# A change to a kernel

A Trainium2 kernel in raw Bass. Each change is traced through the code before it is run; then its result is given, and at the end why.

## The inputs

From the reference program:

~~~python
D_MODEL = 1024
BATCH = 1
SEQ = 256
DEPTH = 2
CHUNK = 64
Q_BLOCK = 128
N_A_LAYERS = DEPTH // 2
MLA_HEADS = 8
QK_NOPE = 128
QK_ROPE = 64
V_HEAD = 128
Q_LORA = 384
KV_LORA = 256
ROPE_BASE = 10000.0
SB_HEADS = 8
SB_HEAD = 128
D_FF = 2816
N_EXPERTS = 8
TOP_K = 2
D_FF_EXPERT = 2816
EPS = 1e-6
kernel_name = "yoco_mla_stickbreaking_moe_trunk"
_drawn_inputs = setup_inputs
def setup_inputs(seed: int = 0) -> dict:
    key = jax.random.key(seed)
    keys = iter(jax.random.split(key, 64))
    f32 = jnp.float32
    def w(shape, fan_in):
        return jax.random.normal(next(keys), shape, f32) * (fan_in ** -0.5)
    def g(n):
        return 1.0 + 0.01 * jax.random.normal(next(keys), (n,), f32)
    d = {}
    d["x"] = jax.random.normal(next(keys), (BATCH, SEQ, D_MODEL), f32)
    offsets = jax.random.randint(next(keys), (BATCH, 1), 0, 4096, dtype=jnp.int32)
    d["positions"] = offsets + jnp.arange(SEQ, dtype=jnp.int32)[None, :]
    def add_mla(i):
        d[f"attn_norm_{i}"] = g(D_MODEL)
        d[f"mla_w_down_{i}"] = w((D_MODEL, Q_LORA + KV_LORA + QK_ROPE), D_MODEL)
        d[f"mla_q_norm_{i}"] = g(Q_LORA)
        d[f"mla_w_uq_{i}"] = w((Q_LORA, MLA_HEADS * (QK_NOPE + QK_ROPE)), Q_LORA)
        d[f"mla_kv_norm_{i}"] = g(KV_LORA)
        d[f"mla_w_ukv_{i}"] = w((KV_LORA, MLA_HEADS * (QK_NOPE + V_HEAD)), KV_LORA)
        d[f"mla_w_o_{i}"] = w((MLA_HEADS * V_HEAD, D_MODEL), MLA_HEADS * V_HEAD)
    def add_sb(i):
        d[f"attn_norm_{i}"] = g(D_MODEL)
        d[f"sb_w_q_{i}"] = w((D_MODEL, SB_HEADS * SB_HEAD), D_MODEL)
        d[f"sb_w_o_{i}"] = w((SB_HEADS * SB_HEAD, D_MODEL), SB_HEADS * SB_HEAD)
    def add_dense(i):
        d[f"ffn_norm_{i}"] = g(D_MODEL)
        d[f"ffn_w_gate_up_{i}"] = w((D_MODEL, 2 * D_FF), D_MODEL)
        d[f"ffn_w_down_{i}"] = w((D_FF, D_MODEL), D_FF)
    def add_moe(i):
        d[f"ffn_norm_{i}"] = g(D_MODEL)
        d[f"moe_router_{i}"] = w((D_MODEL, N_EXPERTS), D_MODEL)
        d[f"moe_w_gate_up_{i}"] = w((N_EXPERTS, D_MODEL, 2 * D_FF_EXPERT), D_MODEL)
        d[f"moe_w_down_{i}"] = w((N_EXPERTS, D_FF_EXPERT, D_MODEL), D_FF_EXPERT)
    add_mla(0); add_dense(0)
    add_mla(1); add_moe(1)
    d["kv_shared_norm"] = g(D_MODEL)
    d["kv_shared_w"] = w((D_MODEL, 2 * SB_HEADS * SB_HEAD), D_MODEL)
    add_sb(2); add_dense(2)
    add_sb(3); add_moe(3)
    d["final_norm"] = g(D_MODEL)
    return d
def setup_inputs(seed=0):
    import zlib
    import numpy as np
    out = dict(_drawn_inputs(seed))
    spreads = {}
    factors = {'attn_norm_0': 3.372,
     'mla_q_norm_0': 8.0,
     'mla_kv_norm_0': 8.0,
     'ffn_norm_0': 3.881,
     'attn_norm_1': 8.0,
     'ffn_norm_1': 4.006,
     'kv_shared_norm': 7.728,
     'final_norm': 5.741}
    for name, (base, spread) in spreads.items():
        noise = np.random.default_rng([zlib.crc32(name.encode()), seed]).standard_normal(out[name].shape)
        drawn = base * np.exp(spread * noise) if base else spread * noise
        out[name] = __import__('jax').numpy.asarray(drawn.astype(out[name].dtype))
    for name, factor in factors.items():
        out[name] = (out[name] * factor).astype(out[name].dtype)
    return out
~~~

## The kernel

This version passes the check below. Parts that the changes do not touch are left out, as marked.

~~~python
import numpy as np
from contextlib import ExitStack
import concourse.bass as bass
from concourse import mybir
F32 = mybir.dt.float32
F32R = mybir.dt.float32r
I32 = mybir.dt.int32
ALU = mybir.AluOpType
ACT = mybir.ActivationFunctionType
AX = mybir.AxisListType.X
P = 128
SEQ, D = 256, 1024
TC = SEQ // P
KD = D // P
HEADS = 8
Q_LORA, KV_LORA, ROPE = 384, 256, 64
DOWN = Q_LORA + KV_LORA + ROPE
QH = P + ROPE
CC = (Q_LORA + KV_LORA) // P
FF = 2816
N_EXP = 8
CHUNK = 64
EPS = 1e-6
MLA_SCALE = float(QH) ** -0.5
SB_SCALE = float(P) ** -0.5
NEG = -1e30
RAW = 11
RING = 6
HALF = 1024
GW = 256
NG = FF // GW
FU = 3 * NG
FH = 2 * FU
FC = FF // P
H_DOWN, H_UQ, H_UKV, H_WO = 0, 8, 14, 18
H_FFN = 26
GA = 6
H_FFN_B = H_FFN + 6 * GA
H_SBK = H_FFN + FH
H_SBQ, H_SBV, H_SBO = H_SBK + 8, H_SBK + 16, H_SBK + 24
H_MOE = H_SBK + 32
U_MOE = H_MOE // 2
AHEAD = (RING + 4 + 1) // 2
assert H_MOE % 2 == 0 and FU % RAW == 0 and FH % RING == 0
ITEMS = 12
G_ATTN0, G_Q, G_KV, G_FFN0, G_KVSH, G_ATTN1, G_FFN1, G_ALL = 0, 8, 11, 13, 21, 29, 37, 45
def half_width(h):
    return DOWN if h < H_UQ else 4 * QH if h < H_UKV else HALF
def gain_of(h):
    for first, last, g, chunks in ((H_DOWN, H_UQ, G_ATTN0, KD), (H_UQ, H_UKV, G_Q, 3), (H_UKV, H_WO, G_KV, 2),
                                   (H_SBK, H_SBQ, G_KVSH, KD), (H_SBQ, H_SBV, G_ATTN1, KD), (H_SBV, H_SBO, G_KVSH, KD)):
        if first <= h < last:
            return g + (h - first) % chunks
    return None
def build(nc, t, out):
    with ExitStack() as ctx:
        def sb(name, shape, dt=F32):
            return ctx.enter_context(nc.sbuf_tensor(name, shape, dt))
        def sem(name):
            return ctx.enter_context(nc.semaphore(name))
# ... lines 61 to 69 left out
        before = sb("before", [P, P])
# ... lines 71 to 77 left out
        rb = sb("rb", [P, SEQ])
        ident_r = sb("ident_r", [P, P], F32R)
        hide_r = sb("hide_r", [P, P], F32R)
        one = sb("one", [P, 1])
        table_scratch = sb("table_scratch", [P, 1])
        router = sb("router", [P, KD, N_EXP])
        pm_tab = sb("pm_tab", [P, ITEMS, 2, TC])
        g_tab = sb("g_tab", [P, ITEMS, TC])
        item_expert = sb("item_expert", [P, ITEMS], I32)
        n_items_i = sb("n_items_i", [P, 1], I32)
        pm = sb("pm", [P, 2, TC])
        gt = sb("gt", [P, TC])
        def over(*specs):
            with ExitStack() as e:
                return [e.enter_context(nc.sbuf_tensor(n, s, d)) for n, s, d in specs]
        kT, qT, v, qrT, krT, chi, clo = over(
            ("kT", [P, HEADS, SEQ], F32), ("qT", [P, HEADS, SEQ], F32), ("v", [P, TC, D], F32),
            ("qrT", [P, 4, SEQ], F32), ("krT", [P, SEQ], F32),
            ("chi", [P, CC, SEQ], F32R), ("clo", [P, CC, SEQ], F32R))
        squares_out_0, cn, _, rot, rt, kr, _, prob, probT, hide, grow = over(
            ("squares_out_0", [P, TC, D], F32), ("cn", [P, TC, Q_LORA + KV_LORA], F32), ("gap0", [P, 768], F32),
            ("rot", [P, TC, HEADS, ROPE], F32), ("rt", [P, 2, HEADS, ROPE // 2], F32),
            ("kr", [P, TC, 2 * ROPE], F32),
            ("gap1", [P, 5 * SEQ + 256], F32), ("prob", [P, 2, 384], F32), ("probT", [P, 2, 384], F32),
            ("hide", [P, P], F32), ("grow", [P, P], F32))
        diag, = over(("diag", [P, TC, P], F32))
        _, ang, ang_k, cos, sin, invf, posi, posf, mx, nmx, rs, rr, css, cfac, qscale, half_mask = over(
            ("gap2", [P, 6 * 1024 + 1280 + 2560], F32), ("ang", [P, TC, 32], F32), ("ang_k", [P, TC, 32], F32),
            ("cos", [P, TC, 32], F32), ("sin", [P, TC, 32], F32), ("invf", [P, 32], F32),
            ("posi", [P, TC], I32), ("posf", [P, TC], F32),
            ("mx", [P, HEADS, 2], F32), ("nmx", [P, HEADS, 2], F32), ("rs", [P, HEADS, 2], F32),
            ("rr", [P, HEADS, 2], F32), ("css", [P, 2, TC], F32), ("cfac", [P, 2, TC], F32),
            ("qscale", [P, 2, TC], F32), ("half_mask", [P, 192], F32))
        hhi, hlo, xm, gu, sel, selT = over(
            ("hhi", [P, 2 * GA, SEQ], F32R), ("hlo", [P, 2 * GA, SEQ], F32R),
            ("xm", [P, TC, D], F32), ("gu", [P, 2, TC, GW], F32), ("sel", [P, TC, P], F32),
            ("selT", [P, SEQ], F32R))
        gbc = gu[:, :, :, :].rearrange("p a c g -> p (a c g)")
        ehi = hhi[:, :, :].rearrange("p c t -> p (c t)").rearrange("p (c t) -> p c t", t=P)
        elo = hlo[:, :, :].rearrange("p c t -> p (c t)").rearrange("p (c t) -> p c t", t=P)
        skT, sqT, sv, sp = over(
            ("skT", [P, HEADS, SEQ], F32), ("sqT", [P, HEADS, SEQ], F32), ("sv", [P, TC, D], F32),
            ("sp", [P, HEADS, 384], F32))
        lg, lg2, oh1, oh2, sc8, msk, gates, posn, ovf, csum, selr, prod, m1, m2, den, best, \
            rank, cnt, tf, xr = over(
                *[(f"rt_{n}", [P, TC, N_EXP], F32) for n in
                  ("lg", "lg2", "oh1", "oh2", "sc8", "msk", "gates", "posn")],
                ("rt_ovf", [P, N_EXP], F32), ("rt_csum", [P, N_EXP], F32), ("rt_selr", [P, 3, N_EXP], F32),
                ("rt_prod", [P, 3, N_EXP], F32), ("rt_m1", [P, TC], F32), ("rt_m2", [P, TC], F32),
                ("rt_den", [P, TC], F32), ("rt_best", [P, TC], F32), ("rt_rank", [P, N_EXP], F32),
                ("rt_cnt", [P, N_EXP], F32), ("rt_tf", [P, ITEMS], F32),
                ("xr", [P, KD, SEQ], F32))
        yout, yg = over(("yout", [P, TC, D], F32), ("yg", [P, TC, D], F32))
        ps = ctx.enter_context(nc.psum_tensor("ps", [P, 8, 512], F32))
        landed = [sem(f"landed{i}") for i in range(RAW)]
# ... lines 133 to 148 left out
        TRS = 4
# ... lines 150 to 178 left out
        def raw_half(hh):
            return raw[:, (hh // 2) % RAW, (hh % 2) * HALF:(hh % 2) * HALF + half_width(hh)]
        def w_hi(hh):
            return whi[:, hh % RING, :]
        def w_lo(hh):
            return wlo[:, hh % RING, :]
        def bank_gu(x, c, par):
            return par if x == 2 else 2 * par + c
        def bank_tr(x, par):
            return 2 + par if x == 2 else 4 + par
        def bank_out(x, c, n):
            return 4 + n if x == 2 else (6 + n if c == 0 else n)
        def parity(x, j):
            return (j + 1) % 2 if x == 1 else j % 2
        X_BANKS = [(0, 1, 2, 3), (4, 6, 5, 7), (0, 2, 1, 3), (0, 2, 1, 3)]
        LAST_TR = 5
        def first_group(x):
            return 1 if x == 2 else 0
        FFN = [(GA, 2, H_FFN), (NG - GA, 2, H_FFN_B), (NG, 1, H_MOE)]
        @block.sync
        def _(sp_eng):
            def slot_free(u, i=0):
                if u >= RAW:
                    sp_eng.wait_ge(lo_made, i * FH + 2 * (u - RAW) + 2)
            def load(u, halves, i=0):
                slot_free(u, i)
                for dst, src in halves:
                    sp_eng.dma_start(dst, src).then_inc(landed[u % RAW], 16)
            def rows(u, w, r, width=HALF):
                return [(raw[:, u % RAW, n * HALF:n * HALF + width], w[r + n * P:r + (n + 1) * P, :]) for n in range(2)]
            def square(u0, w):
                for n in range(4):
                    load(u0 + n, rows(u0 + n, w, 256 * n))
            def swiglu_unit(u, x_unit, w_gu, w_dn, i=0):
                if x_unit < 2 * NG:
                    j, q = x_unit // 2, x_unit % 2
                    src = w_gu.rearrange("(k p) f -> p k f", p=P)[:, 4 * q:4 * q + 4, :]
                    dst = raw[:, u % RAW, :].rearrange("p (k f) -> p k f", k=4)
                    load(u, [(dst[:, :, g * GW:(g + 1) * GW], src[:, :, g * FF + j * GW:g * FF + (j + 1) * GW])
                             for g in range(2)], i)
                else:
                    load(u, rows(u, w_dn, (x_unit - 2 * NG) * 256), i)
# ... lines 221 to 226 left out
            def gain_rows(names, row, ready):
                for name, n in names:
                    sp_eng.dma_start(grow[row:row + n, :], t[name].rearrange("(k c) -> k c", c=P)).then_inc(ready, 16)
                    row += n
# ... lines 231 to 234 left out
            for u in range(2, 4):
                load(u, rows(u, t["mla_w_down_0"], u * 256, DOWN))
            sp_eng.dma_start(posi[:, :], t["positions"].rearrange("a (c p) -> p (a c)", p=P),
                             allow_slow_non_contiguous=True).then_inc(pos_in, 16)
            sp_eng.dma_start(router[:, :, :], t["moe_router_1"].rearrange("(k p) e -> p k e", p=P)).then_inc(pos_in, 16)
            for hh0, w, ks, cols in ((H_UQ, t["mla_w_uq_0"], 3, 4 * QH), (H_UKV, t["mla_w_ukv_0"], 2, HALF)):
# ... lines 241 to 253 left out
            def expert(e):
                return (t["moe_w_gate_up_1"][bass.ds(e, 1), :, :].rearrange("a k f -> (a k) f"),
                        t["moe_w_down_1"][bass.ds(e, 1), :, :].rearrange("a k f -> (a k) f"))
            def item_loads(i, now):
                for n in range(AHEAD, FU):
                    swiglu_unit(U_MOE + n, n, *now, i=i)
            def first_loads(i, following):
                for n in range(AHEAD):
                    swiglu_unit(U_MOE + FU + n, n, *following, i=i)
# ... lines 263 to 280 left out
            for c in range(TC):
                sp_eng.wait_ge(y_ready[c], 1)
                sp_eng.dma_start(out[0, c * P:(c + 1) * P, :], yout[:, c, :]).then_inc(stored, 16)
            sp_eng.wait_ge(stored, 16 * TC)
        @block.gpsimd
        def _(pool):
            n = [0]
            def step(ins):
                n[0] += 1
                ins.then_inc(pool_step, 1)
                pool.wait_ge(pool_step, n[0])
            step(nc.gpsimd.memset(ident[:, :], 0.0))
            nc.gpsimd.affine_select(out=ident[:, :], in_=ident[:, :], compare_op=ALU.not_equal, fill=1.0,
                                    base=0, pattern=[[-1, P]], channel_multiplier=1).then_inc(ident_ready, 1)
            inv = 1.0 / (10000.0 ** (np.arange(0, ROPE, 2, dtype=np.float64) / ROPE))
            for c in range(ROPE // 2):
                nc.gpsimd.memset(invf[:, c:c + 1], float(np.float32(inv[c])))
            nc.gpsimd.memset(minus_half[:, :], -0.5)
            nc.gpsimd.memset(one[:, :], 1.0)
            nc.gpsimd.memset(ones[:, :], 1.0)
            nc.gpsimd.memset(neg_ones[:, :], -1.0)
            nc.gpsimd.memset(half_mask[0:1, 0:64], 1.0)
            nc.gpsimd.memset(half_mask[0:1, 64:128], 0.0)
            nc.gpsimd.memset(half_mask[0:1, 128:192], NEG)
            nc.gpsimd.memset(hide[:, :], 0.0)
            step(nc.gpsimd.memset(before[:, :], 0.0))
            nc.gpsimd.affine_select(out=before[:, :], in_=before[:, :], compare_op=ALU.is_ge, fill=1.0,
                                    base=0, pattern=[[-1, P]], channel_multiplier=1)
            nc.gpsimd.affine_select(out=hide[:, :], in_=hide[:, :], compare_op=ALU.is_gt, fill=NEG,
                                    base=0, pattern=[[1, P]], channel_multiplier=-1)
            nc.gpsimd.affine_select(out=neg_from[:, :], in_=neg_ones[:, :], compare_op=ALU.is_ge, fill=0.0,
                                    base=0, pattern=[[-1, P]], channel_multiplier=1)
            nc.gpsimd.iota(iota[:, :], [[1, P]], base=0, channel_multiplier=0,
                           allow_small_or_imprecise_dtypes=True).then_inc(consts, 1)
            def norm(k):
                pool.wait_ge(ss_ready[k], 2)
                step(nc.gpsimd.tensor_scalar(ms[:, k, :], ss[:, k, :], 1.0 / D, EPS, ALU.mult, ALU.add))
                nc.gpsimd.tensor_tensor(rstd[:, k, :], ms[:, k, :], minus_half[:, 0:TC], ALU.pow).then_inc(rstd_ready[k], 1)
            norm(0)
            pool.wait_ge(rstd_ready[0], 1)
            pool.wait_ge(c_ss, 4)
            for m, width in ((0, Q_LORA), (1, KV_LORA)):
                step(nc.gpsimd.tensor_tensor(cfac[:, m, :], css[:, m, :], rstd[:, 0, :], ALU.mult))
                step(nc.gpsimd.tensor_tensor(cfac[:, m, :], cfac[:, m, :], rstd[:, 0, :], ALU.mult))
                step(nc.gpsimd.tensor_scalar(cfac[:, m, :], cfac[:, m, :], 1.0 / width, EPS, ALU.mult, ALU.add))
                step(nc.gpsimd.tensor_tensor(cfac[:, m, :], cfac[:, m, :], minus_half[:, 0:TC], ALU.pow))
                step(nc.gpsimd.tensor_tensor(cfac[:, m, :], cfac[:, m, :], rstd[:, 0, :], ALU.mult))
            nc.gpsimd.tensor_scalar(qscale[:, 1, :], cfac[:, 0, :], -MLA_SCALE, None, ALU.mult)
            nc.gpsimd.tensor_scalar(qscale[:, 0, :], cfac[:, 0, :], MLA_SCALE, None, ALU.mult).then_inc(cfac_ready, 1)
            for k in range(1, 5):
                norm(k)
        @block.scalar
        def _(act):
            steps = [0]
            def step(ins):
                steps[0] += 1
                ins.then_inc(act_step, 1)
                act.wait_ge(act_step, steps[0])
            def copy(o, i, scale=1.0):
                return nc.scalar.activation(o, i, ACT.Copy, scale=scale)
            def split_high(hh, i=0):
                u = hh // 2
                act.wait_ge(landed[u % RAW], i * (32 * FU // RAW) + 32 * (u // RAW + 1))
                if hh >= RING:
                    act.wait_ge(used, i * FH + hh - RING + 1)
                g = gain_of(hh)
                copy(w_hi(hh)[:, 0:half_width(hh)], raw_half(hh),
                     scale=1.0 if g is None else gcol[:, g:g + 1]).then_inc(hi_made, 1)
            def split_high_unit(hh, i=0):
                if gain_of(hh) is not None:
                    split_high(hh)
                    split_high(hh + 1)
                    return
                u = hh // 2
                act.wait_ge(landed[u % RAW], i * (32 * FU // RAW) + 32 * (u // RAW + 1))
                act.wait_ge(used, i * FH + hh - RING + 2)
                copy(whi[:, hh % RING:hh % RING + 2, :].rearrange("p a w -> p (a w)"), raw[:, u % RAW, :]).then_inc(hi_made, 2)
            def squares(n, c, junk):
                nc.scalar.activation(junk, h[:, c, :], ACT.Square, accum_out=ss[:, n, c:c + 1]).then_inc(ss_ready[n], 1)
            def x_high(n, gain=None, banks=range(4)):
                for b in banks:
                    act.wait_ge(x_tr[n], b + 1)
                    if gain is None:
                        copy(xhi[:, 2 * b:2 * b + 2, :], ps[:, X_BANKS[n][b], :].rearrange("p (a s) -> p a s", a=2)
                             ).then_inc(xhi_ready[n], 2)
                        continue
                    for k in (2 * b, 2 * b + 1):
                        copy(xhi[:, k, :], ps[:, X_BANKS[n][b], (k % 2) * SEQ:(k % 2 + 1) * SEQ],
                             scale=gcol[:, gain + k:gain + k + 1]).then_inc(xhi_ready[n], 1)
# ... lines 370 to 386 left out
            act.wait_ge(rc_ready, 2)
            nc.scalar.activation(sin[:, :, :], ang[:, :, :], ACT.Sin).then_inc(sin_ready, 1)
            nc.scalar.activation(cos[:, :, :], ang_k[:, :, :], ACT.Sin).then_inc(sin_ready, 1)
            for hh in range(11, 14):
                split_high(hh)
# ... lines 392 to 399 left out
            act.wait_ge(ckv_ready, 2)
            nc.scalar.activation(squares_out_0[:, 1, 0:Q_LORA], cn[:, 0, 0:Q_LORA], ACT.Square, accum_out=css[:, 0, 0:1]).then_inc(c_ss, 1)
            nc.scalar.activation(squares_out_0[:, 1, Q_LORA:Q_LORA + KV_LORA], cn[:, 0, Q_LORA:], ACT.Square,
                                 accum_out=css[:, 1, 0:1]).then_inc(c_ss, 1)
            nc.scalar.activation(table_scratch[:, :], one[:, :], ACT.Exp)
            def queries(b):
                copy(qT[:, 2 * b:2 * b + 2, :].rearrange("p a s -> p (a s)"), ps[:, b, :]).then_inc(qT_ready, 1)
# ... lines 407 to 425 left out
            def values(g):
                copy(v[:, 0, g * 512:(g + 1) * 512], ps[:, 4 + 2 * g, :], scale=cfac[:, 1, 0:1]).then_inc(v_ready[0], 1)
            act.wait_ge(cfac_ready, 1)
            act.wait_ge(used, H_UKV + 2)
# ... lines 430 to 434 left out
            def mla_exp(hd):
                act.wait_ge(max_done, hd + 1)
                if hd >= 2:
                    act.wait_ge(pt_done, hd - 1)
                for c, (a, b) in enumerate(((0, 128), (128, 384))):
                    nc.scalar.activation(prob[:, hd % 2, a:b], ps[:, hd % 3, a:b], ACT.Exp, bias=nmx[:, hd, c:c + 1],
                                         scale=qscale[:, 0, c:c + 1], accum_out=rs[:, hd, c:c + 1]).then_inc(exp_done, 1)
            mla_exp(0)
            mla_exp(1)
# ... lines 444 to 455 left out
            def ffn(x, i=0):
                n, nt, base = FFN[x]
                def silu(j):
                    act.wait_ge(used, i * FH + base + 4 * (j + 1))
                    for c in range(nt):
                        if j >= 2 and c == 0:
                            act.wait_ge(gu_tr[x], i * n + j - 1)
                        nc.scalar.activation(gu[:, j % 2, c, :], ps[:, bank_gu(x, c, parity(x, j)), 0:GW], ACT.Silu,
                                             scale=1.0 if x == 2 else rstd[:, 1, c:c + 1]).then_inc(silu_done[x], 1)
                def high(j):
                    act.wait_ge(gu_tr[x], i * n + j + 1)
                    src = ps[:, bank_tr(x, j % 2), 0:2 * nt * P]
                    dst = ehi[:, 2 * j:2 * j + 2, :] if nt == 1 else hhi[:, 2 * j:2 * j + 2, :]
                    copy(dst.rearrange("p a s -> p (a s)"), src).then_inc(h_hi[x], 1)
                for j in range(first_group(x), n):
# ... lines 471 to 474 left out
                    for m in range(0, 4, 2):
                        split_high_unit(base + RING + 4 * j + m, i)
                silu(n - 1)
                high(n - 2)
                for f in range(2 * n):
                    if f == 2 * n - 1 and x == 2:
                        act.wait_ge(used, i * FH + H_MOE + FH)
                        for m in range(2):
                            copy(xhi[:, 4 * m:4 * m + 4, P:SEQ], ps[:, 4 + m, :].rearrange("p (a s) -> p a s", a=4)).then_inc(y_hi, 1)
                    split_high(base + RING + 4 * n + f, i)
                    if f == LAST_TR:
                        high(n - 1)
# ... lines 487 to 497 left out
            def four(g):
                return sp[:, 4 * g:4 * g + 4, :], ps[:, 4 * g:4 * g + 4, 0:384]
            def softplus_part(g):
                step(nc.scalar.activation(four(g)[0], four(g)[0], ACT.Exp, scale=-1.0))
                nc.scalar.activation(four(g)[0], four(g)[0], ACT.Ln, bias=one[:, 0:1]).then_inc(ln_done, 1)
            def absolute(g):
                act.wait_ge(z_done, 4 * g + 4)
                step(nc.scalar.activation(four(g)[0], four(g)[1], ACT.Abs))
            def attend(g):
                for hd in range(4 * g, 4 * g + 4):
                    act.wait_ge(c_done, hd + 1)
                    nc.scalar.activation(sp[:, hd, :], ps[:, hd, 0:384], ACT.Exp).then_inc(a_ready, 1)
            def heads_high(g):
                for hd in range(4 * g, 4 * g + 4):
                    act.wait_ge(so_done, hd + 1)
                    copy(xhi[:, hd, :], ps[:, hd, 0:SEQ]).then_inc(so_hi, 1)
# ... lines 514 to 577 left out
        def _(dve):
            V = nc.vector
            steps = [0]
            def step(ins):
                steps[0] += 1
                ins.then_inc(dve_step, 1)
                dve.wait_ge(dve_step, steps[0])
            def split_low(hh, i=0):
                dve.wait_ge(hi_made, i * FH + hh + 1)
                w, g = half_width(hh), gain_of(hh)
                hi = w_hi(hh)[:, 0:w].bitcast(F32)
                if g is None:
                    V.tensor_tensor(w_lo(hh)[:, 0:w], raw_half(hh), hi, ALU.subtract).then_inc(lo_made, 1)
                else:
                    V.scalar_tensor_tensor(out=w_lo(hh)[:, 0:w], in0=raw_half(hh), scalar=gcol[:, g:g + 1], in1=hi,
                                           op0=ALU.mult, op1=ALU.subtract).then_inc(lo_made, 1)
            def split_low_unit(hh, i=0):
                if gain_of(hh) is not None:
                    split_low(hh)
                    split_low(hh + 1)
                    return
                dve.wait_ge(hi_made, i * FH + hh + 2)
                s = slice(hh % RING, hh % RING + 2)
                V.tensor_tensor(wlo[:, s, :].rearrange("p a w -> p (a w)"), raw[:, (hh // 2) % RAW, :],
                                whi[:, s, :].bitcast(F32).rearrange("p a w -> p (a w)"), ALU.subtract).then_inc(lo_made, 2)
            def squares(n, c, junk):
                V.tensor_tensor_reduce(out=junk, in0=h[:, c, :], in1=h[:, c, :], scale=1.0, scalar=0.0,
                                       op0=ALU.mult, op1=ALU.add, accum_out=ss[:, n, c:c + 1]).then_inc(ss_ready[n], 1)
            def row_factors(n, col):
                for c in range(TC):
                    V.tensor_scalar(diag[:, c, :] if n == 0 else sp[:, c, 0:P], ident[:, :], col(c), None, ALU.mult).then_inc(rb_diag, 1)
            def x_low(n, gain=None, banks=range(4)):
                for b in banks:
                    dve.wait_ge(xhi_ready[n], 2 * b + 2)
                    if gain is None:
                        V.tensor_tensor(xlo[:, 2 * b:2 * b + 2, :], ps[:, X_BANKS[n][b], :].rearrange("p (a s) -> p a s", a=2),
                                        xhi[:, 2 * b:2 * b + 2, :].bitcast(F32), ALU.subtract).then_inc(xlo_ready[n], 2)
                        continue
                    for k in (2 * b, 2 * b + 1):
                        V.scalar_tensor_tensor(out=xlo[:, k, :], in0=ps[:, X_BANKS[n][b], (k % 2) * SEQ:(k % 2 + 1) * SEQ],
                                               scalar=gcol[:, gain + k:gain + k + 1], in1=xhi[:, k, :].bitcast(F32),
                                               op0=ALU.mult, op1=ALU.subtract).then_inc(xlo_ready[n], 1)
# ... lines 620 to 628 left out
            dve.wait_ge(consts, 1)
            step(V.tensor_copy(posf[:, :], posi[:, :]))
            for c in range(TC):
                last = V.tensor_scalar(ang[:, c, :], invf[:, :], posf[:, c:c + 1], None, ALU.mult)
            step(last)
            PI, MAGIC = 3.1415925, 12582912.0
            C1 = float(np.float32(6.28125))
            C2 = float(np.float32(np.float32(2 * np.pi - C1).view(np.uint32) & np.uint32(0xFFFFF000)).astype(np.uint32).view(np.float32))
            C3 = float(np.float32(2 * np.pi - C1 - C2))
            step(V.tensor_scalar(ang_k[:, :, :], ang[:, :, :], 1.0 / (2 * np.pi), MAGIC, ALU.mult, ALU.add))
            step(V.tensor_scalar(ang_k[:, :, :], ang_k[:, :, :], MAGIC, None, ALU.subtract))
            for part in (C1, C2, C3):
                step(V.scalar_tensor_tensor(out=ang[:, :, :], in0=ang_k[:, :, :], scalar=-part, in1=ang[:, :, :],
                                            op0=ALU.mult, op1=ALU.add))
            step(V.tensor_scalar(ang_k[:, :, :], ang[:, :, :], PI, -2 * np.pi, ALU.is_gt, ALU.mult))
            step(V.tensor_tensor(ang[:, :, :], ang[:, :, :], ang_k[:, :, :], ALU.add))
            step(V.tensor_scalar(ang_k[:, :, :], ang[:, :, :], -PI, 2 * np.pi, ALU.is_lt, ALU.mult))
            step(V.tensor_tensor(ang[:, :, :], ang[:, :, :], ang_k[:, :, :], ALU.add))
            step(V.tensor_scalar(ang_k[:, :, :], ang[:, :, :], np.pi / 2, None, ALU.add))
            over_pi = rt[:, :, 0, :]
            step(V.tensor_scalar(over_pi, ang_k[:, :, :], PI, -2 * np.pi, ALU.is_gt, ALU.mult))
            step(V.tensor_tensor(ang_k[:, :, :], ang_k[:, :, :], over_pi, ALU.add))
            V.tensor_scalar(ang[:, :, :], ang[:, :, :], PI, -PI, ALU.min, ALU.max).then_inc(rc_ready, 1)
            V.tensor_scalar(ang_k[:, :, :], ang_k[:, :, :], PI, -PI, ALU.min, ALU.max).then_inc(rc_ready, 1)
            V.tensor_copy(ident_r[:, :], ident[:, :])
            step(V.tensor_copy(hide_r[:, :], hide[:, :]))
            dve.wait_ge(g_ready, 2)
            split_low(8)
            for n in range(2):
                dve.wait_ge(x_in[n], 16)
            squares(0, 1, squares_out_0[:, 1, :])
            for hh in range(9, 14):
                split_low(hh)
            dve.wait_ge(used, H_UQ)
            for c in range(TC):
                V.tensor_copy(cn[:, c, Q_LORA:], ps[:, 5 + 2 * c, 0:KV_LORA]).then_inc(ckv_ready, 1)
            dve.wait_ge(rstd_ready[0], 1)
            for c in range(TC):
                V.tensor_scalar(kr[:, c, ROPE:2 * ROPE], ps[:, 5 + 2 * c, KV_LORA:KV_LORA + ROPE], rstd[:, 0, c:c + 1], None,
                                ALU.mult).then_inc(kr_scaled, 1)
            for b in range(3):
                dve.wait_ge(chi_ready, b + 1)
                n = min(2, CC - 2 * b)
                V.tensor_tensor(clo[:, 2 * b:2 * b + n, :], ps[:, b, 0:n * SEQ].rearrange("p (a s) -> p a s", a=n),
                                chi[:, 2 * b:2 * b + n, :].bitcast(F32), ALU.subtract).then_inc(clo_ready, 1)
            def rope(x1, x2, co, si, t1, t2, o1, o2, done=None):
                step(V.tensor_tensor(t1, x1, co, ALU.mult))
                step(V.tensor_tensor(t2, x2, si, ALU.mult))
                step(V.tensor_tensor(o1, t1, t2, ALU.subtract))
                step(V.tensor_tensor(t1, x1, si, ALU.mult))
                step(V.tensor_tensor(t2, x2, co, ALU.mult))
                if done is None:
                    step(V.tensor_tensor(o2, t1, t2, ALU.add))
                else:
                    V.tensor_tensor(o2, t1, t2, ALU.add).then_inc(done, 1)
# ... lines 684 to 686 left out
            x = kr[:, :, ROPE:2 * ROPE]
            rope(x[:, :, 0:R2], x[:, :, R2:ROPE], cos[:, :, :], sin[:, :, :], rt[:, 0, 0:2, :], rt[:, 1, 0:2, :],
                 kr[:, :, 0:R2], kr[:, :, R2:ROPE])
            V.tensor_copy(kr[:, :, ROPE:2 * ROPE], kr[:, :, 0:ROPE]).then_inc(kr_ready, 1)
            dve.wait_ge(cq_ready, 2)
            dve.wait_ge(ckv_ready, 2)
            V.tensor_tensor_reduce(out=squares_out_0[:, 0, 0:Q_LORA], in0=cn[:, 1, 0:Q_LORA], in1=cn[:, 1, 0:Q_LORA], scale=1.0, scalar=0.0,
                                   op0=ALU.mult, op1=ALU.add, accum_out=css[:, 0, 1:2]).then_inc(c_ss, 1)
            V.tensor_tensor_reduce(out=squares_out_0[:, 0, Q_LORA:Q_LORA + KV_LORA], in0=cn[:, 1, Q_LORA:], in1=cn[:, 1, Q_LORA:], scale=1.0,
                                   scalar=0.0, op0=ALU.mult, op1=ALU.add, accum_out=css[:, 1, 1:2]).then_inc(c_ss, 1)
            def rope_queries(g):
                dve.wait_ge(rot_done, g + 1)
                x = ps[:, 4 + g, :].rearrange("p (c a r) -> p c a r", c=TC, r=ROPE)
                for c in range(TC):
                    co = cos[:, c, :].unsqueeze(1).to_broadcast([P, 4, R2])
                    si = sin[:, c, :].unsqueeze(1).to_broadcast([P, 4, R2])
                    o = rot[:, c, 4 * g:4 * g + 4, :]
                    rope(x[:, c, :, 0:R2], x[:, c, :, R2:ROPE], co, si, rt[:, 0, 4 * c:4 * c + 4, :], rt[:, 1, 4 * c:4 * c + 4, :],
                         o[:, :, 0:R2], o[:, :, R2:ROPE], rot_ready)
# ... lines 706 to 708 left out
            dve.wait_ge(cfac_ready, 1)
            row_factors(0, lambda c: cfac[:, 1, c:c + 1])
            dve.wait_ge(rot_ready, 2)
            rope_queries(1)
# ... lines 713 to 720 left out
            def values(g):
                V.tensor_scalar(v[:, 1, g * 512:(g + 1) * 512], ps[:, 5 + 2 * g, :], cfac[:, 1, 1:2], None, ALU.mult).then_inc(v_ready[1], 1)
            dve.wait_ge(used, H_UKV + 2)
            values(0)
# ... lines 725 to 728 left out
            def mla_max(hd):
                dve.wait_ge(s_done, hd + 1)
                V.tensor_reduce(mx[:, hd, 0:1], ps[:, hd % 3, 0:128], AX, ALU.max)
                step(V.tensor_reduce(mx[:, hd, 1:2], ps[:, hd % 3, 128:384], AX, ALU.max))
                V.tensor_tensor(nmx[:, hd, :], mx[:, hd, :], qscale[:, 1, :], ALU.mult).then_inc(max_done, 1)
            def mla_low(hd):
                dve.wait_ge(o_hi, hd + 1)
                V.tensor_tensor(xlo[:, hd, :], ps[:, hd % 3, 0:SEQ], xhi[:, hd, :].bitcast(F32), ALU.subtract).then_inc(o_lo, 1)
            def normalise(hd):
                dve.wait_ge(exp_done, 2 * hd + 2)
                step(V.reciprocal(rr[:, hd, :], rs[:, hd, :]))
                for c, (a, b) in enumerate(((0, 128), (128, 384))):
                    V.tensor_scalar(prob[:, hd % 2, a:b], prob[:, hd % 2, a:b], rr[:, hd, c:c + 1], None, ALU.mult).then_inc(pn_ready, 1)
            mla_max(0)
            mla_max(1)
# ... lines 744 to 752 left out
            def residual(ready, bank):
                for n in range(2):
                    for c in range(TC):
                        hv = h[:, c, n * 512:(n + 1) * 512]
                        V.tensor_tensor(hv, ps[:, bank(c, n), :], hv, ALU.add).then_inc(ready, 1)
            dve.wait_ge(used, H_FFN)
            residual(h_ready[1], lambda c, n: 4 + 2 * c + n)
            def ffn(x, i=0):
                n, nt, base = FFN[x]
                def gate(j):
                    for c in range(nt):
                        dve.wait_ge(silu_done[x], (i * n + j) * nt + c + 1)
                        g = gu[:, j % 2, c, :]
                        up = ps[:, bank_gu(x, c, parity(x, j)), GW:2 * GW]
                        if x == 2:
                            V.tensor_tensor(g, up, g, ALU.mult).then_inc(gated[x], 1)
                        else:
                            V.scalar_tensor_tensor(out=g, in0=up, scalar=rstd[:, 1, c:c + 1], in1=g,
                                                   op0=ALU.mult, op1=ALU.mult).then_inc(gated[x], 1)
                def low(j):
                    dve.wait_ge(h_hi[x], i * n + j + 1)
                    src = ps[:, bank_tr(x, j % 2), 0:2 * nt * P]
                    hi = ehi[:, 2 * j:2 * j + 2, :] if nt == 1 else hhi[:, 2 * j:2 * j + 2, :]
                    lo = elo[:, 2 * j:2 * j + 2, :] if nt == 1 else hlo[:, 2 * j:2 * j + 2, :]
                    V.tensor_tensor(lo.rearrange("p a s -> p (a s)"), src, hi.bitcast(F32).rearrange("p a s -> p (a s)"),
                                    ALU.subtract).then_inc(h_lo[x], 1)
                for j in range(first_group(x), n):
# ... lines 780 to 783 left out
                    for m in range(0, 4, 2):
                        split_low_unit(base + RING + 4 * j + m, i)
                    if x == 2 and j == 4:
                        V.tensor_copy(gt[:, :], g_tab[:, bass.ds(i, 1), :].rearrange("p a c -> p (a c)")).then_inc(gt_ready, 1)
# ... lines 788 to 795 left out
                for f in range(2 * n):
# ... lines 797 to 801 left out
                    if x != 1 or f < 2 * n - 1:
                        split_low(base + RING + 4 * n + f, i)
                    if f == LAST_TR:
                        low(n - 1)
                    if f == 17 and x == 2:
                        gathered_low(i + 1)
            def gathered_low(item):
                for b in range(2):
                    dve.wait_ge(xe_hi, item * KD + 4 * b + 4)
                    for k in range(4 * b, 4 * b + 4):
                        V.scalar_tensor_tensor(out=xlo[:, k, 0:P], in0=ps[:, 6 + b, (k % 4) * P:(k % 4 + 1) * P],
                                               scalar=gcol[:, G_FFN1 + k:G_FFN1 + k + 1], in1=xhi[:, k, 0:P].bitcast(F32),
                                               op0=ALU.mult, op1=ALU.subtract).then_inc(xe_lo, 1)
# ... lines 815 to 822 left out
            def evacuate(dst, bank0, ready, scale):
                for b in range(4):
                    V.scalar_tensor_tensor(out=dst[:, 2 * b:2 * b + 2, :], in0=ps[:, bank0 + b, :].rearrange("p (a s) -> p a s", a=2),
                                           scalar=scale, in1=rb[:, :].unsqueeze(1).to_broadcast([P, 2, SEQ]),
                                           op0=ALU.mult, op1=ALU.mult).then_inc(ready, 1)
            def softplus(g):
                dve.wait_ge(ln_done, g + 1)
                V.scalar_tensor_tensor(out=sp[:, 4 * g:4 * g + 4, :], in0=ps[:, 4 * g:4 * g + 4, 0:384], scalar=0.0,
                                       in1=sp[:, 4 * g:4 * g + 4, :], op0=ALU.max, op1=ALU.add).then_inc(sp_ready, 1)
            def heads_low(g):
                for hd in range(4 * g, 4 * g + 4):
                    dve.wait_ge(so_hi, hd + 1)
                    V.tensor_tensor(xlo[:, hd, :], ps[:, hd, 0:SEQ], xhi[:, hd, :].bitcast(F32), ALU.subtract).then_inc(so_lo, 1)
# ... lines 836 to 879 left out
            def per_token(a):
                return a.unsqueeze(2).to_broadcast([P, TC, N_EXP])
            rank_b = rank[:, :].unsqueeze(1).to_broadcast([P, TC, N_EXP])
            def pick(logits, largest, chosen):
                step(V.tensor_reduce(largest, logits, AX, ALU.max))
                step(V.tensor_tensor(sc8[:, :, :], logits, per_token(largest), ALU.is_equal))
                step(V.tensor_tensor(sc8[:, :, :], sc8[:, :, :], rank_b, ALU.mult))
                step(V.tensor_reduce(best[:, :], sc8[:, :, :], AX, ALU.max))
                step(V.tensor_tensor(chosen, sc8[:, :, :], per_token(best[:, :]), ALU.is_equal))
# ... lines 889 to 959 left out
        def _(pe):
            def mm3(o, a_hi, a_lo, b_hi, b_lo, start, stop):
                pe.matmul(o, a_hi, b_hi, start=start, stop=False, skip_group_check=True)
                pe.matmul(o, a_lo, b_hi, start=False, stop=False, skip_group_check=True)
                return pe.matmul(o, a_hi, b_lo, start=False, stop=stop, skip_group_check=True)
            def mm(o, a, b, start, stop):
                return pe.matmul(o, a, b, start=start, stop=stop, skip_group_check=True)
            def transpose_x(n, first, second):
                for b in range(4):
                    if b % 2 == 0:
                        pe.wait_ge(*(second if b else first))
                    for k in (2 * b, 2 * b + 1):
                        for c in range(TC):
                            last = pe.transpose(ps[:, X_BANKS[n][b], (k % 2) * SEQ + c * P:(k % 2) * SEQ + (c + 1) * P],
                                                h[:, c, k * P:(k + 1) * P], ident[:, :])
                    last.then_inc(x_tr[n], 1)
            def tokens_out(k, hh, banks, width=512):
                for c in range(TC):
                    for n in range(2):
                        w = slice(n * 512, (n + 1) * 512)
                        last = mm3(ps[:, banks[c][n], :], xhi[:, k, c * P:(c + 1) * P], xlo[:, k, c * P:(c + 1) * P],
                                   w_hi(hh)[:, w], w_lo(hh)[:, w], k == 0, k == KD - 1)
                last.then_inc(used, 1)
            def features_out(k, hh, bank0):
                for hd in range(HEADS):
                    w = slice(hd * P, (hd + 1) * P)
                    last = mm3(ps[:, bank0 + hd // 2, (hd % 2) * SEQ:(hd % 2 + 1) * SEQ], w_hi(hh)[:, w], w_lo(hh)[:, w],
                               xhi[:, k, :], xlo[:, k, :], k == 0 and hd % 2 == 0, k == KD - 1)
                last.then_inc(used, 1)
# ... lines 989 to 1014 left out
            def query_features(g):
                for hd in range(4 * g, 4 * g + 4):
                    for k in range(3):
                        hh = H_UQ + 3 * g + k
                        w = slice((hd % 4) * QH, (hd % 4) * QH + P)
                        last = mm3(ps[:, hd // 2, (hd % 2) * SEQ:(hd % 2 + 1) * SEQ], w_hi(hh)[:, w], w_lo(hh)[:, w],
                                   chi[:, k, :], clo[:, k, :], k == 0 and hd % 2 == 0, k == 2)
                    if hd % 2 and hd < HEADS - 1:
                        last.then_inc(qn_done, 1)
                return last
            def query_rotary(g):
                for c in range(TC):
                    for k in range(3):
                        hh = H_UQ + 3 * g + k
                        r_hi, r_lo = (f(hh)[:, 0:4 * QH].rearrange("p (a r) -> p a r", r=QH)[:, :, P:QH] for f in (w_hi, w_lo))
                        last = mm3(ps[:, 4 + g, c * SEQ:(c + 1) * SEQ].rearrange("p (a r) -> p a r", r=ROPE),
                                   chi[:, k, c * P:(c + 1) * P], clo[:, k, c * P:(c + 1) * P], r_hi, r_lo,
                                   k == 0 and c == 0, k == 2)
                last.then_inc(rot_done, 1)
# ... lines 1034 to 1045 left out
            for c in range(TC):
                last = mm(ps[:, 6, c * P:(c + 1) * P], ones[:, :], diag[:, c, :], c == 0, c == TC - 1)
            last.then_inc(rb_mm, 1)
            for hd in range(HEADS):
# ... lines 1050 to 1068 left out
                last.then_inc(rot_tr, 1)
            for g in range(2):
                if g == 1:
                    pe.wait_ge(qrT_ready, 2)
                for c in range(TC):
                    for k in range(2):
                        hh = H_UKV + 2 * g + k
                        v_hi, v_lo = (f(hh).rearrange("p (a r) -> p a r", r=2 * P)[:, :, P:2 * P] for f in (w_hi, w_lo))
                        last = mm3(ps[:, 4 + c + 2 * g, :].rearrange("p (a r) -> p a r", r=P),
                                   chi[:, 3 + k, c * P:(c + 1) * P], clo[:, 3 + k, c * P:(c + 1) * P], v_hi, v_lo,
                                   k == 0, k == 1)
                last.then_inc(used, 2)
            def scores(hd):
                b = hd % 3
                if hd >= 3:
                    pe.wait_ge(o_lo, hd - 2)
                lo = (hd % 2) * ROPE
                for c, (a, e) in enumerate(((0, 128), (128, 384))):
                    mm(ps[:, b, a:e], qT[:, hd, c * P:(c + 1) * P], kT[:, hd, 0:e - a], c == 0, False)
                for c, (a, e) in enumerate(((0, 128), (128, 384))):
                    mm(ps[:, b, a:e], qrT[lo:lo + ROPE, hd // 2, c * P:(c + 1) * P], krT[lo:lo + ROPE, 0:e - a], False, False)
                for a in (CHUNK, 128 + 192):
                    last = mm(ps[:, b, a:a + CHUNK], half_mask[0:1, 0:P], half_mask[0:1, P:P + CHUNK], False, True)
                last.then_inc(s_done, 1)
            def outputs(hd):
                pe.wait_ge(probT_ready, hd + 1)
                o = ps[:, hd % 3, :]
                mm(o[:, 0:SEQ], v[:, 0, hd * P:(hd + 1) * P], probT[:, hd % 2, 0:SEQ], True, False)
                mm(o[:, P:SEQ], v[:, 1, hd * P:(hd + 1) * P], probT[:, hd % 2, SEQ:384], False, True).then_inc(o_done, 1)
            pe.wait_ge(qrT_ready, 2)
            pe.wait_ge(kT_ready, 4)
            scores(0)
            scores(1)
            for c in range(TC):
                pe.wait_ge(v_ready[c], 2)
            for hd in range(HEADS):
                pe.wait_ge(pn_ready, 2 * hd + 2)
                if hd >= 1:
                    pe.wait_ge(probT_ready, hd)
                for n in range(3):
                    last = pe.transpose(ps[:, 3, n * P:(n + 1) * P], prob[:, hd % 2, n * P:(n + 1) * P], ident[:, :])
                last.then_inc(pt_done, 1)
                if hd + 2 < HEADS:
                    scores(hd + 2)
# ... lines 1113 to 1120 left out
            def products(x, j, i=0):
                n, nt, base = FFN[x]
                if j >= 2:
                    pe.wait_ge(gated[x], (i * n + j - 1) * nt)
                for m in range(4):
                    hh = base + 4 * j + m
                    pe.wait_ge(lo_made, i * FH + hh + 1)
                    if j == 0:
# ... lines 1129 to 1140 left out
            def ffn(x, i=0):
                n, nt, base = FFN[x]
                def transposes(j):
                    pe.wait_ge(gated[x], (i * n + j + 1) * nt)
                    if j >= 2:
                        pe.wait_ge(h_lo[x], i * n + j - 1)
                    for b in range(2):
                        for c in range(nt):
                            o = (b * nt + c) * P
                            last = pe.transpose(ps[:, bank_tr(x, j % 2), o:o + P], gu[:, j % 2, c, b * P:(b + 1) * P], ident[:, :])
                    last.then_inc(gu_tr[x], 1)
# ... lines 1152 to 1160 left out
                for f in range(2 * n):
                    hh = base + 4 * n + f
                    pe.wait_ge(lo_made, i * FH + hh + 1)
                    if f % 2 == 0:
# ... lines 1165 to 1175 left out
            def gather(item):
                pe.wait_ge(sel_ready, item * 2 + 2)
                if not isinstance(item, int):
                    pe.wait_ge(selT_ready, item)
                for k in range(KD):
                    o = ps[:, 6 + k // 4, (k % 4) * P:(k % 4 + 1) * P]
                    for c in range(TC):
                        last = mm(o, xm[:, c, k * P:(k + 1) * P], sel[:, c, :], c == 0 and k % 4 == 0, c == TC - 1)
                    if k % 4 == 3:
                        last.then_inc(gathered, 1)
            def transpose_sel(item):
                pe.wait_ge(xe_lo, item * KD + KD)
                for c in range(TC):
                    last = pe.transpose(ps[:, 6, c * P:(c + 1) * P], sel[:, c, :], ident[:, :])
                last.then_inc(sel_tr, 1)
# ... lines 1191 to 1193 left out
            def logits(g):
                for hd in range(4 * g, 4 * g + 4):
                    z = ps[:, hd, :]
                    mm(z[:, 0:SEQ], skT[:, hd, 0:P], sqT[:, hd, :], True, False)
                    mm(z[:, SEQ:384], skT[:, hd, P:SEQ], sqT[:, hd, P:SEQ], False, False)
                    mm(z[:, 0:P], ident_r[:, :], hide_r[:, :], False, False)
                    mm(z[:, SEQ:384], ident_r[:, :], hide_r[:, :], False, True).then_inc(z_done, 1)
            def suffix_sums(g):
                pe.wait_ge(sp_ready, g + 1)
                for hd in range(4 * g, 4 * g + 4):
                    z, s = ps[:, hd, :], sp[:, hd, :]
                    mm(z[:, 0:SEQ], neg_from[:, :], s[:, 0:SEQ], False, False)
                    mm(z[:, SEQ:384], neg_from[:, :], s[:, SEQ:384], False, False)
                    mm(z[:, P:SEQ], neg_ones[:, :], s[:, SEQ:384], False, True).then_inc(c_done, 1)
            def sb_outputs(g):
                for hd in range(4 * g, 4 * g + 4):
                    pe.wait_ge(a_ready, hd + 1)
                    o = ps[:, hd, :]
                    mm(o[:, 0:SEQ], sv[:, 0, hd * P:(hd + 1) * P], sp[:, hd, 0:SEQ], True, False)
                    mm(o[:, P:SEQ], sv[:, 1, hd * P:(hd + 1) * P], sp[:, hd, SEQ:384], False, True).then_inc(so_done, 1)
            transpose_x(2, (h_ready[2], 6), (h_ready[2], 8))
            for k in range(KD):
                pe.wait_ge(xlo_ready[2], k + 1)
                if k == 5:
                    pe.wait_ge(rb_diag, 4)
                    for c in range(TC):
                        last = mm(ps[:, 0, c * P:(c + 1) * P], ones[:, :], sp[:, c, 0:P], c == 0, c == TC - 1)
                    last.then_inc(rb_mm, 1)
                pe.wait_ge(lo_made, H_SBK + k + 1)
# ... lines 1223 to 1249 left out
            for k in range(KD):
# ... lines 1251 to 1254 left out
                for c in range(TC):
                    last = mm(ps[:, 5, c * N_EXP:(c + 1) * N_EXP], xr[:, k, c * P:(c + 1) * P], router[:, k, :],
                              k == 0 and c == 0, k == KD - 1)
            last.then_inc(lg_done, 1)
            pe.wait_ge(msk_ready, 1)
            mm(ps[:, 5, 16:24], before[:, :], msk[:, 0, :], False, True)
            mm(ps[:, 5, 24:32], ones[:, :], msk[:, 0, :], False, False)
            mm(ps[:, 5, 24:32], before[:, :], msk[:, 1, :], False, True)
            mm(ps[:, 5, 32:40], ones[:, :], msk[:, 0, :], False, False)
            mm(ps[:, 5, 32:40], ones[:, :], msk[:, 1, :], False, True).then_inc(pos_done, 1)
            pe.wait_ge(xm_ready, 2)
            gather(0)
# ... lines 1267 to 1270 left out
            with pe.Fori(0, n_items) as i:
# ... lines 1272 to 1275 left out
                for c in range(TC):
                    for n in range(2):
                        o = ps[:, 2 + 2 * c + n, :].rearrange("p (a s) -> p a s", a=4)
                        w = selT[:, c * P:(c + 1) * P]
                        mm(o, w, xhi[:, 4 * n:4 * n + 4, P:SEQ], True, False)
                        mm(o, w, xlo[:, 4 * n:4 * n + 4, P:SEQ], False, True).then_inc(scattered, 1)
                transpose_sel(i + 1)
INPUTS = ["x", "positions", "attn_norm_0", "mla_w_down_0", "mla_q_norm_0", "mla_w_uq_0", "mla_kv_norm_0",
# ... lines 1284 to 1286 left out
def kernel(**inputs):
# ... lines 1288 to 1291 left out
    for name in INPUTS:
        a = np.ascontiguousarray(inputs[name])
        arrays[f"{name}_dram"] = a
        t[name] = nc.dram_tensor(f"{name}_dram", a.shape, mybir.dt.from_np(a.dtype), kind="ExternalInput").ap()
    out = nc.dram_tensor("out_dram", (1, SEQ, D), F32, kind="ExternalOutput").ap()
# ... lines 1297 to 1300 left out
~~~

## The check

Each version is built for the chip and then run in the instruction-level simulator with its race detector on. The run must end, and the outputs must be finite and agree with the reference within bounds. A version can fail by a data race, a semaphore race, a deadlock, NaN or inf, wrong values, a read of memory that it has not written, or a refusal by the build. The simulator fills memory that was never written with NaN and refuses most reads of bytes that still belong to an earlier tile.

## Change 1, to the kernel above

~~~diff
--- before.py
+++ after.py
@@ -101,13 +101,13 @@
             ("gap1", [P, 5 * SEQ + 256], F32), ("prob", [P, 2, 384], F32), ("probT", [P, 2, 384], F32),
             ("hide", [P, P], F32), ("grow", [P, P], F32))
         diag, = over(("diag", [P, TC, P], F32))
-        _, ang, ang_k, cos, sin, invf, posi, posf, mx, nmx, rs, rr, css, cfac, qscale, half_mask = over(
+        _, ang, ang_k, cos, sin, invf, posi, posf, mx, nmx, rs, rr, css, cfac, qscale, half_mask, half_mask_r = over(
             ("gap2", [P, 6 * 1024 + 1280 + 2560], F32), ("ang", [P, TC, 32], F32), ("ang_k", [P, TC, 32], F32),
             ("cos", [P, TC, 32], F32), ("sin", [P, TC, 32], F32), ("invf", [P, 32], F32),
             ("posi", [P, TC], I32), ("posf", [P, TC], F32),
             ("mx", [P, HEADS, 2], F32), ("nmx", [P, HEADS, 2], F32), ("rs", [P, HEADS, 2], F32),
             ("rr", [P, HEADS, 2], F32), ("css", [P, 2, TC], F32), ("cfac", [P, 2, TC], F32),
-            ("qscale", [P, 2, TC], F32), ("half_mask", [P, 192], F32))
+            ("qscale", [P, 2, TC], F32), ("half_mask", [P, P], F32), ("half_mask_r", [P, P], F32R))
         hhi, hlo, xm, gu, sel, selT = over(
             ("hhi", [P, 2 * GA, SEQ], F32R), ("hlo", [P, 2 * GA, SEQ], F32R),
             ("xm", [P, TC, D], F32), ("gu", [P, 2, TC, GW], F32), ("sel", [P, TC, P], F32),
@@ -299,13 +299,13 @@
             nc.gpsimd.memset(one[:, :], 1.0)
             nc.gpsimd.memset(ones[:, :], 1.0)
             nc.gpsimd.memset(neg_ones[:, :], -1.0)
-            nc.gpsimd.memset(half_mask[0:1, 0:64], 1.0)
-            nc.gpsimd.memset(half_mask[0:1, 64:128], 0.0)
-            nc.gpsimd.memset(half_mask[0:1, 128:192], NEG)
+            nc.gpsimd.memset(half_mask[:, :], 0.0)
             nc.gpsimd.memset(hide[:, :], 0.0)
             step(nc.gpsimd.memset(before[:, :], 0.0))
             nc.gpsimd.affine_select(out=before[:, :], in_=before[:, :], compare_op=ALU.is_ge, fill=1.0,
                                     base=0, pattern=[[-1, P]], channel_multiplier=1)
+            nc.gpsimd.affine_select(out=half_mask[:, CHUNK:P], in_=half_mask[:, CHUNK:P], compare_op=ALU.is_ge, fill=NEG,
+                                    base=-CHUNK, pattern=[[0, CHUNK]], channel_multiplier=1)
             nc.gpsimd.affine_select(out=hide[:, :], in_=hide[:, :], compare_op=ALU.is_gt, fill=NEG,
                                     base=0, pattern=[[1, P]], channel_multiplier=-1)
             nc.gpsimd.affine_select(out=neg_from[:, :], in_=neg_ones[:, :], compare_op=ALU.is_ge, fill=0.0,
@@ -651,6 +651,7 @@
             V.tensor_scalar(ang[:, :, :], ang[:, :, :], PI, -PI, ALU.min, ALU.max).then_inc(rc_ready, 1)
             V.tensor_scalar(ang_k[:, :, :], ang_k[:, :, :], PI, -PI, ALU.min, ALU.max).then_inc(rc_ready, 1)
             V.tensor_copy(ident_r[:, :], ident[:, :])
+            V.tensor_copy(half_mask_r[:, :], half_mask[:, :])
             step(V.tensor_copy(hide_r[:, :], hide[:, :]))
             dve.wait_ge(g_ready, 2)
             split_low(8)
@@ -1087,8 +1088,8 @@
                     mm(ps[:, b, a:e], qT[:, hd, c * P:(c + 1) * P], kT[:, hd, 0:e - a], c == 0, False)
                 for c, (a, e) in enumerate(((0, 128), (128, 384))):
                     mm(ps[:, b, a:e], qrT[lo:lo + ROPE, hd // 2, c * P:(c + 1) * P], krT[lo:lo + ROPE, 0:e - a], False, False)
-                for a in (CHUNK, 128 + 192):
-                    last = mm(ps[:, b, a:a + CHUNK], half_mask[0:1, 0:P], half_mask[0:1, P:P + CHUNK], False, True)
+                for a in (0, SEQ):
+                    last = mm(ps[:, b, a:a + P], ident_r[:, :], half_mask_r[:, :], False, True)
                 last.then_inc(s_done, 1)
             def outputs(hd):
                 pe.wait_ge(probT_ready, hd + 1)
~~~

### Trace

1. The hunks, in order.
 - SBUF overlay: `half_mask` goes from `[P, 192]` to `[P, P]` F32, and `half_mask_r` `[P, P]` F32R follows it at the end of the `gap2` group.
 - Pool set-up: three one-row memsets become one full memset of zero.
 - Pool set-up: an `affine_select` fills part of columns 64 to 127 with `NEG`, between the `before` and `hide` selects.
 - Vector: `V.tensor_copy(half_mask_r, half_mask)` goes between the `ident_r` and `hide_r` copies.
 - Tensor: in `scores`, the two K=1, 64-column mask products become two K=128, 128-column products of `ident_r` with `half_mask_r`, at columns 0 and 256 of bank `hd % 3`. No semaphore count changes.

2. Does the overlay clobber the mask? Each `over` closes its own stack, so every group begins at one base.
 - Group 1: kT, qT, v take 24576 B, qrT 4096, krT 1024, chi 5120, clo 5120; the end is 39936.
 - `gap2` is (6144+1280+2560)*4 = 39936 B, so its small tensors start where `clo` stops.
 - Group 2: 8192+5120+3072+4096+2048+1024+6144+3072+3072+512+512 = 36864.
 - The `hhi` group: 12288*2+8192+4096+1024+1024 = 38912. The `skT` group: 24576+12288 = 36864. The router and `yout` groups are smaller.
 So nothing else reaches past 39936, and both mask tensors lie above it. No alias is possible in either direction.

3. Is there still space? Small tensors before the mask: four of 256 B, invf 128, posi and posf 8 each, four of 64 B, three of 16 B, giving 39936+1024+128+16+256+48 = 41408. The old end was 41408+768 = 42176; the new end is 41408+1024 = 42432, so growth is 256 B.
 The permanent tensors have some declarations left out, so sizes come from their uses: raw 11*8192 = 90112, whi and wlo 49152, h 8192, xhi and xlo 16384, six `[P, P]` constants 3072; total 166912. Then gcol 180, ss, ms and rstd about 120, minus_half about 8, rb 1024, ident_r and hide_r 1024, one and table_scratch 8, router 256, the tables and item scalars 364. That is about 169896.
 Adding 42432 gives about 212328 B. The Trainium skill's SBUF page gives 224 KiB less 16 KiB of descriptor scratch, which is about 212,800 B. About 500 B stay free unpadded.

4. Could padding use that up? With each small tensor rounded to 32 B, the permanent part is about 170144 and the group ends at 41504+1024 = 42528; the sum is 212672, leaving about 150 B. A coarser rounding or an unseen extra tensor could exceed it, so a small uncertainty stays open. The printed lines show a fit.

5. Is the mask pattern right? `affine_select` keeps the input where the comparison holds: `ident` with `not_equal` on p - j puts 1 on the diagonal, which fixes the convention. Here the value is `-CHUNK + p`, step 0 over 64 columns. At p=0 it is -64, not >= 0, so `NEG`; at p=63 it is -1, `NEG`; at p=64 it is 0, kept zero; at p=127 kept. Result: rows 0 to 63, columns 64 to 127 hold `NEG`, all else zero.
 The old product had ones in rows 0 to 63 and `NEG` at columns 64:128 and 320:384. The new one covers 0:128 and 256:384; its `NEG` half falls on 64:128 and 320:384. The first halves add zero. The same score elements are masked.

6. Is the product oriented correctly? The matmul computes `lhsT.T @ rhs`; with the identity as stationary operand, out[p, j] = half_mask_r[p, j]. The partition is the query, since `qT[:, hd, c*P:...]` is stationary in the score products. Zeros times -1e30 are zero, not NaN, because -1e30 is finite in F32R. Reduced precision of `NEG` itself is harmless: the exponential is zero either way. A real score gains exact zero.

7. PSUM state for hd=0, bank 0: c=0 writes 0:128 with start; that clears the bank's bits, as the Trainium skill's PSUM page states. c=1 overwrites 128:384 with bits clear and sets them. The rotary products add. The mask products use start False, so 0:128 and 256:384 add. hd=3 reuses bank 0 after `pe.wait_ge(o_lo, 1)`; hd=7 uses bank 1 after `o_lo` reaches 5. `last.then_inc(s_done, 1)` remains on the final mask product, so `mla_max` at `s_done >= hd + 1` sees one increment per head.

8. Does `affine_select` see the memset? The half_mask and hide memsets precede `step(nc.gpsimd.memset(before...))`, which waits on its own completion. The tensor engine page aside, the Trainium skill's GPSIMD page says core k serves its own 16 partitions and that consecutive instructions are unsafe only when another core's partitions are read. The select reads and writes in place on the same partitions, and each core reaches it after its own earlier share. Input and output cover exactly the same bytes.

9. Is the select finished before the Vector copy? The last set-up instruction, `iota ... .then_inc(consts, 1)`, comes after it in the Pool queue. The question is whether core k's iota share implies its select share: the instruction signals only when all eight cores are done, and each works through its queue in order. `dve.wait_ge(consts, 1)` stands before `posf`, well ahead of the copy. All 128 rows and columns were memset, so no NaN enters it.

10. Does PE see `half_mask_r`? The copy has no increment; the next instruction, `step(V.tensor_copy(hide_r...))`, increments `dve_step` and Vector waits there. Vector is a strict FIFO engine, and the equal-shaped `hide_r` copy finishes after it. Later Vector work, `split_low(8)` and the rope steps, follows that wait. PE reaches `scores(0)` through `pe.wait_ge(qrT_ready, 2)`, which stands downstream of `rot_tr` and thus of Vector's `rot_ready` increments. So both `ident_r` and `half_mask_r` are ordered before the first read.

11. Operand legality: both operands are F32R, SBUF, partition 0, K=128, N=128, in one PSUM bank. `logits` pairs `ident_r` with `hide_r` in the same form, adding to F32 products in an accumulating group. `half_mask_r` is produced by a converting copy into F32R. The old K=1 slices have no other printed reader; `half_mask[0:1` occurs only in the removed lines.

12. Weighing: the mask values, ordering, aliasing and accumulation all close. The riskiest new access is PE's first read of `half_mask_r`, closed by `step(V.tensor_copy(hide_r...))` followed by `pe.wait_ge(qrT_ready, 2)`. The remaining doubt is the SBUF total of step 3, a few hundred bytes inside the limit; failure there would be a build refusal. The forecast is that the version passes.

Verdict before the run: it passes the check (chance of passing: 87 in 100).

### Result

The version passed the check. It also gave the right result on a Trainium2 chip.

## Why change 1 passed

A near version failed with a data race:

~~~text
RaceCondition: Serialization hazard (Pool instruction with Q7 core 4 writing SBUF partitions 64-79 then Pool instruction with Q7 core 0 writing SBUF partitions 64-79): the earlier instruction is Pool instruction #43 and engine Pool is only synchronized with Pool instructions through #5 when the current instruction issues; two Q7 cores both reading, or both writing, the same 16 SBUF partitions at the same time can corrupt data and hang the Pool engine (seen on trn2 hardware). Make the Pool engine wait for the earlier instruction's completion before it issues the current one.
Earlier instruction:
[cut]
~~~

From that version to this one:

~~~diff
--- before.py
+++ after.py
@@ -300,11 +300,11 @@
             nc.gpsimd.memset(ones[:, :], 1.0)
             nc.gpsimd.memset(neg_ones[:, :], -1.0)
-            nc.gpsimd.memset(half_mask[0:CHUNK, 0:CHUNK], 0.0)
-            nc.gpsimd.memset(half_mask[0:CHUNK, CHUNK:P], NEG)
-            nc.gpsimd.memset(half_mask[CHUNK:P, :], 0.0)
+            nc.gpsimd.memset(half_mask[:, :], 0.0)
             nc.gpsimd.memset(hide[:, :], 0.0)
             step(nc.gpsimd.memset(before[:, :], 0.0))
             nc.gpsimd.affine_select(out=before[:, :], in_=before[:, :], compare_op=ALU.is_ge, fill=1.0,
                                     base=0, pattern=[[-1, P]], channel_multiplier=1)
+            nc.gpsimd.affine_select(out=half_mask[:, CHUNK:P], in_=half_mask[:, CHUNK:P], compare_op=ALU.is_ge, fill=NEG,
+                                    base=-CHUNK, pattern=[[0, CHUNK]], channel_multiplier=1)
             nc.gpsimd.affine_select(out=hide[:, :], in_=hide[:, :], compare_op=ALU.is_gt, fill=NEG,
                                     base=0, pattern=[[1, P]], channel_multiplier=-1)
~~~

The deciding rule comes from the message: two Q7 cores must not both be writing the same 16 SBUF partitions at once, so Pool must wait for the earlier instruction before issuing the later one. Cores are counted from the operand's start partition.

In the near version, `nc.gpsimd.memset(half_mask[CHUNK:P, :], 0.0)` starts at partition 64, so its core 0 writes 64-79. A Pool instruction starting at partition 0 gives 64-79 to core 4. The message reports this meeting: core 4 as instruction #43, then core 0, with Pool synchronized only through #5. The earlier side is likely one of the full-height memsets just above, such as `neg_ones`; the message does not name it. The wait in `step(nc.gpsimd.memset(before[:, :], 0.0))` stands after the half_mask memsets, too late for them.

This version writes `nc.gpsimd.memset(half_mask[:, :], 0.0)` and adds NEG by an `affine_select` on `half_mask[:, CHUNK:P]`. The split of rows 0-63 from 64-127 moves from the start partition into `base=-CHUNK` and `channel_multiplier=1`. Both operands start at partition 0, so each core keeps the same 16 partitions, and the `before` step also separates memset from select. The kernel before the change was protected by starting its `half_mask[0:1, ...]` memsets at partition 0.

The trace in hindsight. The forecast was right. Step 8 comes nearest to the deciding point, noting that select and memset use the same partitions, but it never tests start partitions. Its claim that consecutive Pool instructions are "unsafe only when another core's partitions are read" is false: the message reports two cores both writing 64-79. Step 12 accordingly ranks PE's read of `half_mask_r` as riskiest and misses the Pool writes.

The byte sums of steps 2 to 4 recount correctly. The build passing settles the space doubt left open there. Step 10's chain from `rot_ready` to `qrT_ready` rests partly on left-out lines; the pass reports no race on it.

To carry over. When a change to Pool writes splits a tensor by partition, count the Q7 cores from each operand's start partition and look for an unwaited earlier Pool write that gives the same 16 partitions to another core.
